# A change to a kernel

A Trainium2 kernel in Tile. Each change is traced through the code before it is run; then its result is given, and at the end why.

## The inputs

From the reference program:

~~~python
D_MODEL = 2048
BATCH = 1
SEQ = 256
DEPTH = 1
MLA_HEADS = 16
MLA_Q_RANK = 512
MLA_KV_RANK = 256
MLA_NOPE_DIM = 128
MLA_ROPE_DIM = 64
MLA_V_DIM = 128
ROPE_THETA = 10000.0
SWA_Q_HEADS = 32
SWA_KV_HEADS = 4
SWA_HEAD_DIM = 64
SWA_GROUP = SWA_Q_HEADS // SWA_KV_HEADS
WINDOW = 128
BLOCK = 128
REL_BUCKETS = 32
REL_MAX_DIST = 128
D_FF = 5632
CONV_WIDTH = 3
N_BRANCHES = 2
EPS = 1e-6
MLA_WIDTH = MLA_HEADS * MLA_V_DIM
SWA_WIDTH = SWA_Q_HEADS * SWA_HEAD_DIM
SWA_KV_WIDTH = SWA_KV_HEADS * SWA_HEAD_DIM
IN_SPLITS = (MLA_Q_RANK, MLA_KV_RANK, MLA_ROPE_DIM, SWA_WIDTH, SWA_KV_WIDTH, SWA_KV_WIDTH, N_BRANCHES * D_MODEL)
IN_COLS = MLA_Q_RANK + MLA_KV_RANK + MLA_ROPE_DIM + SWA_WIDTH + 2 * SWA_KV_WIDTH + N_BRANCHES * D_MODEL
HEAD_DIM = 128
GRID_W = 64
Q_BLOCK = 128
A_Q_HEADS = 8
A_KV_HEADS = 2
A_GROUP = A_Q_HEADS // A_KV_HEADS
B_HEADS = 8
WIN_ROWS_MAX = 8
WIN_COLS = 16
A_WIDTH = A_Q_HEADS * HEAD_DIM
B_WIDTH = B_HEADS * HEAD_DIM
D_FF_2 = 4 * D_MODEL
def setup_inputs(seed=0):
    out = dict(first_inputs(seed))
    for name, value in second_inputs(seed + 1).items():
        if name != "x":
            out[name + "_2"] = value
    return out
def setup_inputs(seed=0):
    import zlib
    import numpy as np
    out = dict(_drawn_inputs(seed))
    spreads = {}
    factors = {'ffn_conv_b': 8.0,
     'q_norm_2': 8.0,
     'k_norm_2': 8.0,
     'pre_ple_norm_2': 7.006,
     'post_ple_norm_2': 2.73,
     'rel_pos_bias_2': 6.293}
    for name, (base, spread) in spreads.items():
        noise = np.random.default_rng([zlib.crc32(name.encode()), seed]).standard_normal(out[name].shape)
        drawn = base * np.exp(spread * noise) if base else spread * noise
        out[name] = __import__('jax').numpy.asarray(drawn.astype(out[name].dtype))
    for name, factor in factors.items():
        out[name] = (out[name] * factor).astype(out[name].dtype)
    return out
~~~

## The kernel

This version passes the check below. Parts that the changes do not touch are left out, as marked.

~~~python
import math
from contextlib import ExitStack
import numpy as np
import concourse.bass as bass
import concourse.tile as tile
from concourse import mybir
from concourse._compat import with_exitstack
F32 = mybir.dt.float32
F32R = mybir.dt.float32r
I32 = mybir.dt.int32
AF = mybir.ActivationFunctionType
ALU = mybir.AluOpType
AX = mybir.AxisListType
P = 128
T = 256
D = 2048
NEG = -1.0e30
POOL = True
WARM = 0
EPS = 1e-6
GRID_W = 64
def _wst(w):
    k, n = w.shape
    kt, nt = k // P, n // P
    a = w.reshape(kt, P, nt, P).transpose(2, 1, 0, 3)
    if kt >= 8:
        return a.reshape(nt, P, kt // 8, 8 * P).transpose(0, 2, 1, 3).reshape(-1, P, 8 * P)
    g = 8 // kt
    return a.reshape(nt // g, g, P, kt * P).transpose(0, 2, 1, 3).reshape(-1, P, 8 * P)
def _act(w, nw, kp):
    k, n = w.shape
    a = w.reshape(k // P // kp, kp, P, n // nw, nw).transpose(3, 0, 2, 1, 4)
    return a.reshape(-1, P, kp * nw)
_SWA_PERM = [h for i in range(8) for h in (i, 8 + i)] + [h for i in range(8) for h in (16 + i, 24 + i)]
def _layout(inp):
# ... lines 36 to 63 left out
    up = f["ffn_w_up"][0].reshape(D, 2, 44, P).transpose(0, 2, 1, 3).reshape(D, 2 * 5632)
# ... lines 65 to 93 left out
    o["c_t5m"] = np.tile(np.where(valid, 0.0, NEG).astype(np.float32), (32, 1))
# ... lines 95 to 102 left out
    C = np.concatenate([np.cos(row), np.cos(row), np.cos(col), np.cos(col)], 1)
    S = np.concatenate([-np.sin(row), np.sin(row), -np.sin(col), np.sin(col)], 1)
# ... lines 105 to 109 left out
    o["c_win"] = np.tile(win, (1, 4))
    return {k: np.ascontiguousarray(v) for k, v in o.items()}
@with_exitstack
def two_blocks(ctx: ExitStack, tc: tile.TileContext, a, out):
    nc = tc.nc
    big = ctx.enter_context(tc.tile_pool(name="big", bufs=1))
    wp = ctx.enter_context(tc.tile_pool(name="wp", bufs=3))
    cst = ctx.enter_context(tc.tile_pool(name="cst", bufs=1))
    wk = ctx.enter_context(tc.tile_pool(name="wk", bufs=2))
    sm = ctx.enter_context(tc.tile_pool(name="sm", bufs=5))
    pmm = ctx.enter_context(tc.tile_pool(name="pmm", bufs=4, space=bass.MemoryType.PSUM))
    paux = ctx.enter_context(tc.tile_pool(name="paux", bufs=4, space=bass.MemoryType.PSUM))
    dr = ctx.enter_context(tc.tile_pool(name="dr", bufs=1, space=bass.MemoryType.DRAM))
    def tT(name, dt=F32R):
        return big.tile([P, 2, 16, T], dt, tag="T", name=name, bufs=3)
    def tA(name, shape=(P, 2, D)):
        return big.tile(list(shape), F32, tag="A", name=name, bufs=2)
    def tQ(name, shape=(P, D), dt=F32):
        return big.tile(list(shape), dt, tag="Q", name=name, bufs=2)
    def tS(name, shape, dt=F32):
        return big.tile(list(shape), dt, tag="S", name=name, bufs=2)
    def mm_ps(name):
        return pmm.tile([P, 512], F32, tag="mm", name=name)
    def aux_ps(name):
        return paux.tile([P, 512], F32, tag="aux", name=name)
    def small(n, name):
        return sm.tile([P, n], F32, tag=f"sm{n}", name=name)
    ident = cst.tile([P, P], F32, tag="ident", name="ident")
    nc.gpsimd.dma_start(out=ident, in_=a["c_ident"])
    def piece(ap, n, pool=False):
        st = wp.tile([P, n], F32, tag="wst", name="wst")
        nc.sync.dma_start(out=st, in_=ap)
        hi = wp.tile([P, n], F32R, tag="whi", name="whi")
        lo = wp.tile([P, n], F32R, tag="wlo", name="wlo")
        nc.scalar.copy(hi, st)
        (nc.gpsimd if pool else nc.vector).tensor_tensor(out=lo, in0=st, in1=hi.bitcast(F32), op=ALU.subtract)
        return hi, lo
    def wst_first(name, kt, xT, evac):
        xh, xl = xT
        ps = [mm_ps(f"ps_{name}_f{i}") for i in range(4)]
        for g in range(kt // 2):
            hi, lo = piece(a[name + "_f"][g], 8 * P, POOL)
            for j in range(2):
                k = 2 * g + j
                for i in range(4):
                    o = (j * 4 + i) * P
                    wh, wl = hi[:, o:o + P], lo[:, o:o + P]
                    nc.tensor.matmul(ps[i][:, :T], lhsT=wh, rhs=xh[:, k], start=k == 0, stop=False)
                    nc.tensor.matmul(ps[i][:, :T], lhsT=wl, rhs=xh[:, k], start=False, stop=False)
                    nc.tensor.matmul(ps[i][:, :T], lhsT=wh, rhs=xl[:, k], start=False, stop=k == kt - 1)
        for i in range(4):
            evac(i, ps[i][:, :T])
    def wst_tiles(name, tiles, kt, xT, evac, base=0):
        xh, xl = xT
        if kt >= 8:
            for i in tiles:
                ps = mm_ps(f"ps_{name}{i}")
                for h in range(kt // 8):
                    hi, lo = piece(a[name][(i - base) * (kt // 8) + h], 8 * P)
                    for k in range(8):
                        kk = h * 8 + k
                        wh, wl = hi[:, k * P:(k + 1) * P], lo[:, k * P:(k + 1) * P]
                        nc.tensor.matmul(ps[:, :T], lhsT=wh, rhs=xh[:, kk], start=kk == 0, stop=False)
                        nc.tensor.matmul(ps[:, :T], lhsT=wh, rhs=xl[:, kk], start=False, stop=False)
                        nc.tensor.matmul(ps[:, :T], lhsT=wl, rhs=xh[:, kk], start=False, stop=kk == kt - 1)
                evac(i, ps[:, :T])
                yield
        else:
            g = 8 // kt
            for pc in range(len(tiles) // g):
                hi, lo = piece(a[name][pc], 8 * P)
                for j in range(g):
                    i = pc * g + j
                    ps = mm_ps(f"ps_{name}{i}")
                    for k in range(kt):
                        o = (j * kt + k) * P
                        wh, wl = hi[:, o:o + P], lo[:, o:o + P]
                        nc.tensor.matmul(ps[:, :T], lhsT=wh, rhs=xh[:, k], start=k == 0, stop=False)
                        nc.tensor.matmul(ps[:, :T], lhsT=wh, rhs=xl[:, k], start=False, stop=False)
                        nc.tensor.matmul(ps[:, :T], lhsT=wl, rhs=xh[:, k], start=False, stop=k == kt - 1)
                    evac(i, ps[:, :T])
                    yield
    def act_panels(name, panels, nw, kp, kt, k0, k1, xT, evac, koff=0):
        xh, xl = xT
        for pn in panels:
            ps = [mm_ps(f"ps_{name}{pn}_{t}") for t in range(2)]
            for g in range(k0 // kp, k1 // kp):
                hi, lo = piece(a[name][pn * (kt // kp) + g], kp * nw)
                jt = [(j, t) for j in range(kp) for t in range(2)]
                if (g + 1) * kp == k1:
                    jt.sort(key=lambda v: v[1])
                for j, t in jt:
                    k = g * kp + j
                    wh, wl = hi[:, j * nw:(j + 1) * nw], lo[:, j * nw:(j + 1) * nw]
                    if True:
                        sh, sl = xh[:, k - koff, t * P:(t + 1) * P], xl[:, k - koff, t * P:(t + 1) * P]
                        nc.tensor.matmul(ps[t][:, :nw], lhsT=sh, rhs=wh, start=k == k0, stop=False)
                        nc.tensor.matmul(ps[t][:, :nw], lhsT=sh, rhs=wl, start=False, stop=False)
                        nc.tensor.matmul(ps[t][:, :nw], lhsT=sl, rhs=wh, start=False, stop=k == k1 - 1)
            for t in range(2):
                evac(pn, t, ps[t][:, :nw])
            yield
    def act_first(panels, kt, xT):
        xh, xl = xT
        ps = [[mm_ps(f"ps_{name}{pn}_{t}") for t in range(2)] for name, pn, _, _ in panels]
        for g in range(kt // 2):
            for (name, pn, nw, _), pst in zip(panels, ps):
                hi, lo = piece(a[name][pn * (kt // 2) + g], 2 * nw, POOL)
                for j in range(2):
                    k = 2 * g + j
                    wh, wl = hi[:, j * nw:(j + 1) * nw], lo[:, j * nw:(j + 1) * nw]
                    for t in range(2):
                        sh, sl = xh[:, k, t * P:(t + 1) * P], xl[:, k, t * P:(t + 1) * P]
                        nc.tensor.matmul(pst[t][:, :nw], lhsT=sh, rhs=wh, start=k == 0, stop=False)
                        nc.tensor.matmul(pst[t][:, :nw], lhsT=sh, rhs=wl, start=False, stop=False)
                        nc.tensor.matmul(pst[t][:, :nw], lhsT=sl, rhs=wh, start=False, stop=k == kt - 1)
        for (_, pn, nw, evac), pst in zip(panels, ps):
            for t in range(2):
                evac(pn, t, pst[t][:, :nw])
    def run(gen):
        for _ in gen:
            pass
    def weave(main, filler, per):
        fl = iter(filler)
        acc = 0.0
        for _ in main:
            acc += per
            while acc >= 1:
                next(fl, None)
                acc -= 1
        for _ in fl:
            pass
    def rsqrt(ss, n, cols, out=None):
        v = small(cols, "v")
        y = small(cols, "y") if out is None else out
        t = small(cols, "t")
        u = small(cols, "u")
        nc.vector.tensor_scalar(out=v, in0=ss, scalar1=1.0 / n, scalar2=EPS, op0=ALU.mult, op1=ALU.add)
        nc.vector.tensor_scalar(out=y.bitcast(I32), in0=v.bitcast(I32), scalar1=-0.5, scalar2=1597463007.0,
                                op0=ALU.mult, op1=ALU.add)
        nc.vector.tensor_scalar(out=u, in0=v, scalar1=-0.5, scalar2=None, op0=ALU.mult)
        for it in range(3):
            if cols <= 2:
                for c in range(cols):
                    s = slice(c, c + 1)
                    nc.vector.scalar_tensor_tensor(out=t[:, s], in0=y[:, s], scalar=y[:, s], in1=u[:, s],
                                                   op0=ALU.mult, op1=ALU.mult)
            else:
                nc.vector.tensor_tensor(out=t, in0=y, in1=y, op=ALU.mult)
                nc.vector.tensor_tensor(out=t, in0=t, in1=u, op=ALU.mult)
            nc.vector.scalar_tensor_tensor(out=y, in0=t, scalar=1.5, in1=y, op0=ALU.add, op1=ALU.mult)
        return y
    def gain(name, n=D):
        g = tQ(f"g_{name}", (P, n))
        nc.gpsimd.dma_start(out=g, in_=a[name].partition_broadcast(P))
        return g
    def split_to(hi, lo, src):
        nc.scalar.copy(hi, src)
        nc.vector.tensor_tensor(out=lo, in0=src, in1=hi.bitcast(F32), op=ALU.subtract)
    def transpose_split(src, n, hiT, loT, t):
        for g in range(0, n, 4):
            m = min(4, n - g)
            tp = aux_ps("tp")
            for j in range(m):
                nc.tensor.transpose(tp[:, j * P:(j + 1) * P], src[:, (g + j) * P:(g + j + 1) * P], ident)
            v = tp[:, :m * P].rearrange("p (j q) -> p j q", j=m)
            split_to(hiT[:, g:g + m, t * P:(t + 1) * P], loT[:, g:g + m, t * P:(t + 1) * P], v)
    def scaled_split(hT, k, src, g):
        nc.scalar.activation(hT[:, 0, k], src, AF.Copy, scale=g)
        nc.vector.scalar_tensor_tensor(out=hT[:, 1, k], in0=src, scalar=g, in1=hT[:, 0, k].bitcast(F32),
                                       op0=ALU.mult, op1=ALU.subtract)
    def row_stats(x, bc=True):
        ss = cst.tile([P, 2, 4], F32, tag="ss", name="ssx", bufs=2)
        for t in range(2):
            for c in range(4):
                junk = wk.tile([P, 512], F32, tag="p", name="junk", bufs=3)
                nc.scalar.activation(junk, x[:, t, c * 512:(c + 1) * 512], AF.Square, accum_out=ss[:, t, c:c + 1])
        s2 = small(2, "s2")
        nc.vector.tensor_reduce(out=s2, in_=ss, axis=AX.X, op=ALU.add)
        r = cst.tile([P, 2], F32, tag="r", name="r", bufs=2)
        rsqrt(s2, D, 2, out=r)
        if not bc:
            return r, None
        rp = aux_ps("rp")
        for t in range(2):
            nc.tensor.matmul(rp[:, t * P:(t + 1) * P], lhsT=r[:, t:t + 1].to_broadcast([P, P]), rhs=ident,
                             start=True, stop=True)
        R = tQ("R", (P, T))
        nc.vector.tensor_copy(R, rp[:, :T])
        return r, R
    def residual(x, y, ss, gi=None, hT=None):
        if WARM:
            warm()
        s2 = small(2, "s2")
        nc.vector.tensor_reduce(out=s2, in_=ss, axis=AX.X, op=ALU.add)
        r = small(2, "r2")
        rsqrt(s2, D, 2, out=r)
        for c in range(8):
            sl = slice(c * 256, (c + 1) * 256)
            for t in range(2):
                nc.vector.scalar_tensor_tensor(out=x[:, t, sl], in0=y[:, t, sl], scalar=r[:, t:t + 1],
                                               in1=x[:, t, sl], op0=ALU.mult, op1=ALU.add)
            if hT is not None:
                tp = aux_ps("tp")
                for k in range(2):
                    for t in range(2):
                        nc.tensor.transpose(tp[:, k * T + t * P:k * T + (t + 1) * P],
                                            x[:, t, (2 * c + k) * P:(2 * c + k + 1) * P], ident)
                for k in range(2):
                    kt = 2 * c + k
                    scaled_split(hT, kt, tp[:, k * T:(k + 1) * T], gpre[:, gi, kt:kt + 1])
    def warm():
        ps = aux_ps("warm")
        for i in range(WARM):
            nc.tensor.matmul(ps, lhsT=ident, rhs=wz, start=True, stop=True)
    def stats(tag):
        return cst.tile([P, 2, 4], F32, tag="ss", name=f"ss{tag}", bufs=2)
    gpre = cst.tile([P, 5, 16], F32, tag="gpre", name="gpre")
    nc.scalar.dma_start(out=gpre, in_=a["g_pre"])
    xT = tA("xT", (P, 16, T))
    x = tA("x")
    hT = tT("hT")
    hp = (hT[:, 0], hT[:, 1])
    for c in range(8):
        nc.scalar.dma_start(out=xT[:, 2 * c:2 * c + 2], in_=a["xT"][:, 2 * c:2 * c + 2])
        for k in (2 * c, 2 * c + 1):
            scaled_split(hT, k, xT[:, k], gpre[:, 0, k:k + 1])
    for t in range(2):
        nc.gpsimd.dma_start(out=x[:, t], in_=a["x"][t * P:(t + 1) * P, :])
    r1, R1 = row_stats(x)
    causal = cst.tile([P, T], F32, tag="mask", name="causal")
    nc.gpsimd.dma_start(out=causal, in_=a["c_causal"])
    rk = cst.tile([P, 2, T], F32, tag="tab", name="rk")
    rope = rk[:, 0].rearrange("p (t c d) -> p t c d", t=2, c=2)
    krT = rk[:, 1]
    nc.gpsimd.dma_start(out=rope, in_=a["c_rope"])
    relt = wk.tile([32, 32], F32, tag="p", name="relt", bufs=3)
    nc.gpsimd.dma_start(out=relt, in_=a["rel_table"])
    t5 = wk.tile([32, 384], F32, tag="p", name="t5", bufs=3)
    nc.gpsimd.dma_start(out=t5, in_=a["c_t5"])
    t5m = wk.tile([32, 384], F32, tag="pT", name="t5m")
# ... lines 351 to 353 left out
    bsb = wk.tile([32, 384], F32, tag="bias", name="bsb")
    nc.vector.tensor_tensor(out=bsb, in0=bps[:32, :384], in1=t5m, op=ALU.add)
    bdr = dr.tile([32, 384], F32, name="bdr")
    nc.gpsimd.dma_start(out=bdr, in_=bsb)
    sink = cst.tile([P, 32], F32, tag="sink", name="sink")
    nc.gpsimd.dma_start(out=sink, in_=a["swa_sinks"].partition_broadcast(P))
    nsink = cst.tile([P, 32], F32, tag="nsink", name="nsink")
# ... lines 361 to 363 left out
    def latent_norm(ps, n, gt, dst, t):
        junk = wk.tile([P, 512], F32, tag="p", name="junk", bufs=3)
        ss = small(1, "s1")
        nc.scalar.activation(junk[:, :n], ps, AF.Square, scale=r1[:, t:t + 1], accum_out=ss)
        r = rsqrt(ss, n, 1)
        nc.vector.tensor_tensor(out=r, in0=r, in1=r1[:, t:t + 1], op=ALU.mult)
        cn = wk.tile([P, 512], F32, tag="pT", name="cn")
        nc.vector.scalar_tensor_tensor(out=cn[:, :n], in0=ps, scalar=r, in1=gt, op0=ALU.mult, op1=ALU.mult)
        transpose_split(cn, n // P, dst[:, 0], dst[:, 1], t)
    gq = wk.tile([P, 512], F32, tag="bias", name="gq")
    nc.gpsimd.dma_start(out=gq, in_=a["mla_q_norm"].partition_broadcast(P))
    gkv = wk.tile([P, 256], F32, tag="bias", name="gkv")
    nc.gpsimd.dma_start(out=gkv, in_=a["mla_kv_norm"].partition_broadcast(P))
    def ev_cq(pn, t, ps):
        latent_norm(ps, 512, gq, cqT, t)
    def ev_ckv(pn, t, ps):
        latent_norm(ps[:, :256], 256, gkv, ckvT, t)
        kr = wk.tile([P, 64], F32, tag="bias", name="kr")
        nc.scalar.activation(kr, ps[:, 256:320], AF.Copy, scale=r1[:, t:t + 1])
        t1 = wk.tile([P, 2, 64], F32, tag="p", name="kr1", bufs=3)
        t2 = wk.tile([P, 2, 64], F32, tag="pT", name="kr2")
# ... lines 385 to 389 left out
        tp = aux_ps("krtp")
# ... lines 391 to 393 left out
    def rev(v):
        return v.rearrange("p (b q) -> p b q", b=2)[:, :, ::-1]
    def fwd(v):
        return v.rearrange("p (b q) -> p b q", b=2)
    qs = tA("qs", (P, 16, T))
    kvs = tS("kvs", (P, 2, 2, T))
    def ev_ks(i, ps):
        nc.vector.tensor_tensor(out=kvs[:, 0, i], in0=ps, in1=R1, op=ALU.mult)
    def ev_vs(pn, t, ps):
        nc.scalar.activation(kvs[:, 1, t], ps, AF.Copy, scale=r1[:, t:t + 1])
    def ev_qs(i, ps):
        nc.vector.scalar_tensor_tensor(out=rev(qs[:, i]), in0=fwd(ps), scalar=0.125, in1=fwd(R1),
                                       op0=ALU.mult, op1=ALU.mult)
# ... lines 407 to 410 left out
    def ev_gate(i, ps):
        nc.vector.tensor_tensor(out=gT[:, i], in0=ps, in1=R1, op=ALU.mult)
    def swa():
        st = {}
        def scores(i):
            bt = wk.tile([P, 2, T], F32, tag="bias", name="bt")
# ... lines 417 to 424 left out
            for e in range(2):
# ... lines 426 to 431 left out
                p = wk.tile([P, 512], F32, tag="p", name="p", bufs=3)
# ... lines 433 to 455 left out
        def pv(i):
            pp = st.pop(i)
            po_ = aux_ps("pv")
            for e in range(2):
# ... lines 460 to 462 left out
                pT = wk.tile([P, 512], F32, tag="pT", name="pT")
# ... lines 464 to 491 left out
    def ev_qn(i, ps):
        nc.scalar.copy(qn[:, i], ps)
    def ev_kn(i, ps):
        nc.vector.tensor_copy(kn[:, i], ps)
    def ev_va(pn, t, ps):
        nc.scalar.copy(va[:, t, pn * 512:(pn + 1) * 512], ps)
    def ev_qr(pn, t, ps):
        t1 = wk.tile([P, 8, 64], F32, tag="p", name="qr1", bufs=3)
        t2 = wk.tile([P, 8, 64], F32, tag="pT", name="qr2")
# ... lines 501 to 503 left out
        s1 = rope[:, t, 1, 32:].unsqueeze(1).to_broadcast([P, 8, 32])
# ... lines 505 to 509 left out
        tp = aux_ps("qrtp")
# ... lines 511 to 520 left out
    def mla():
        st = {}
        def scores(h):
# ... lines 524 to 530 left out
            p = wk.tile([P, 512], F32, tag="p", name="p", bufs=3)
# ... lines 532 to 543 left out
        def pv(h):
            p = st.pop(h)
            tp = aux_ps("ptp")
            for j in range(3):
                nc.tensor.transpose(tp[:, j * P:(j + 1) * P], p[:, j * P:(j + 1) * P], ident)
            pT = wk.tile([P, 512], F32, tag="pT", name="pT")
            nc.scalar.copy(pT[:, :384], tp[:, :384])
            po = aux_ps("pv")
            nc.tensor.matmul(po[:, 0:256], lhsT=va[:, 0, h * P:(h + 1) * P], rhs=pT[:, 0:256], start=True, stop=False)
            nc.tensor.matmul(po[:, 128:256], lhsT=va[:, 1, h * P:(h + 1) * P], rhs=pT[:, 256:384],
                             start=False, stop=True)
            nc.vector.tensor_copy(qn[:, h], po[:, :T])
# ... lines 556 to 561 left out
    def ev_swa(i, ps):
        nc.vector.tensor_tensor(out=gT[:, 16 + i], in0=ps, in1=gT[:, 16 + i], op=ALU.mult)
# ... lines 564 to 567 left out
    mT = tT("mT")
    def ev_mla(i, ps):
        m = wk.tile([P, T], F32, tag="p", name="m", bufs=3)
        nc.vector.tensor_tensor(out=m, in0=ps, in1=gT[:, i], op=ALU.mult)
        nc.gpsimd.tensor_tensor(out=m, in0=m, in1=gT[:, 16 + i], op=ALU.add)
        split_to(mT[:, 0, i], mT[:, 1, i], m)
# ... lines 574 to 578 left out
    ss = stats("a")
    def make_ev(y, ss, g, acc, last):
        def ev(pn, t, ps):
            sl = slice(pn * 512, (pn + 1) * 512)
            if not last:
                if acc:
                    nc.vector.tensor_tensor(out=y[:, t, sl], in0=ps, in1=y[:, t, sl], op=ALU.add)
                else:
                    nc.scalar.copy(y[:, t, sl], ps)
                return
            junk = wk.tile([P, 512], F32, tag="p", name="junk", bufs=3)
            if acc:
                nc.vector.tensor_tensor(out=y[:, t, sl], in0=ps, in1=y[:, t, sl], op=ALU.add)
                nc.scalar.activation(junk, y[:, t, sl], AF.Square, accum_out=ss[:, t, pn:pn + 1])
                nc.gpsimd.tensor_tensor(out=y[:, t, sl], in0=y[:, t, sl], in1=g[:, sl], op=ALU.mult)
            else:
                nc.scalar.activation(junk, ps, AF.Square, accum_out=ss[:, t, pn:pn + 1])
                nc.vector.tensor_tensor(out=y[:, t, sl], in0=ps, in1=g[:, sl], op=ALU.mult)
        return ev
    g = gain("norm_mix_post")
    run(act_panels("w_out", range(4), 512, 2, 16, 0, 16, (mT[:, 0], mT[:, 1]), make_ev(y, ss, g, False, True)))
    hT = tT("hT2")
    residual(x, y, ss, 1, hT)
    r2, R2 = row_stats(x)
    hp = (hT[:, 0], hT[:, 1])
    cw = cst.tile([P, 3, 44], F32, tag="cw", name="cw")
    nc.gpsimd.dma_start(out=cw, in_=a["conv_w"])
    cb = cst.tile([P, 44], F32, tag="cb", name="cb")
    nc.gpsimd.dma_start(out=cb, in_=a["conv_b"])
    y = tA("yf")
    ss = stats("b")
    g = gain("norm_ffn_post")
    def ffn_up(blk, gt, base):
        hold = {}
        def ev(i, ps):
            j = i // 2
            if i % 2 == 0:
                av = wk.tile([P, T], F32, tag="pT", name="av")
                nc.vector.tensor_tensor(out=av, in0=ps, in1=R2, op=ALU.mult)
                c = wk.tile([P, T], F32, tag="p", name="c", bufs=3)
                nc.scalar.activation(c, av, AF.Identity, bias=cb[:, j:j + 1], scale=cw[:, 2, j:j + 1])
                nc.vector.scalar_tensor_tensor(out=c[:, 1:], in0=av[:, :T - 1], scalar=cw[:, 1, j:j + 1],
                                               in1=c[:, 1:], op0=ALU.mult, op1=ALU.add)
                nc.vector.scalar_tensor_tensor(out=c[:, 2:], in0=av[:, :T - 2], scalar=cw[:, 0, j:j + 1],
                                               in1=c[:, 2:], op0=ALU.mult, op1=ALU.add)
                nc.scalar.activation(c, c, AF.Gelu_apprx_tanh)
                nc.gpsimd.tensor_tensor(out=c, in0=c, in1=R2, op=ALU.mult)
                hold[j] = c
            else:
                c = hold.pop(j)
                nc.vector.tensor_tensor(out=c, in0=ps, in1=c, op=ALU.mult)
                split_to(gt[:, 0, j - base], gt[:, 1, j - base], c)
        lo = 2 * blk[0]
        if lo == 0:
            wst_first("w_up", 16, hp, ev)
            lo = 4
        run(wst_tiles("w_up", range(lo, 2 * blk[1]), 16, hp, ev, base=4))
    def down(name, kt, blk, gt, first, last):
        run(act_panels(name, range(4), 512, 2, kt, blk[0], blk[1], (gt[:, 0], gt[:, 1]),
                       make_ev(y, ss, g, not first, last), koff=blk[0]))
    def blocked_ffn(blocks, up, dn_name, kt):
        gts = {}
        for b, blk in enumerate(blocks):
            gts[b] = tT("gb")
            up(blk, gts[b], blk[0])
            if b >= 1:
                down(dn_name, kt, blocks[b - 1], gts.pop(b - 1), b == 1, False)
        b = len(blocks) - 1
        down(dn_name, kt, blocks[b], gts.pop(b), False, True)
    blocked_ffn([(0, 16), (16, 32), (32, 44)], ffn_up, "w_down", 44)
    hT = tT("hT3")
    residual(x, y, ss, 2, hT)
    r3, R3 = row_stats(x)
    hp = (hT[:, 0], hT[:, 1])
    win = cst.tile([P, T], F32, tag="mask", name="win")
    nc.gpsimd.dma_start(out=win, in_=a["c_win"])
    axial = cst.tile([P, 2, 2, P], F32, tag="tab", name="axial")
    nc.gpsimd.dma_start(out=axial, in_=a["c_axial"])
    gqk = tS("gqk", (P, 2, P))
    nc.gpsimd.dma_start(out=gqk[:, 0], in_=a["q_norm_2"].partition_broadcast(P))
# ... lines 659 to 664 left out
    ssq = cst.tile([P, 2, 10], F32, tag="ssq", name="ssq")
    def ev_qkva(pn, t, ps):
# ... lines 667 to 671 left out
        junk = wk.tile([P, 512], F32, tag="p", name="junk", bufs=3)
# ... lines 673 to 680 left out
    def rope_a(t):
# ... lines 682 to 686 left out
        for h0, nh in ((0, 4), (4, 4), (8, 2)):
            v = rv[:, h0:h0 + nh]
            t1 = wk.tile([P, 4, P], F32, tag="p", name="ra1", bufs=3)
            t2 = wk.tile([P, 4, P], F32, tag="pT", name="ra2")
# ... lines 691 to 699 left out
            for j in range(nh):
                nc.tensor.transpose(tp[:, j * P:(j + 1) * P], t1[:, j], ident)
            nc.scalar.copy(qka[:, h0:h0 + nh, t * P:(t + 1) * P],
                           tp[:, :nh * P].rearrange("p (j q) -> p j q", j=nh))
    act_first([("w_qkva", 0, 512, ev_qkva), ("w_qkva", 1, 512, ev_qkva)], 16, hp)
    run(act_panels("w_qkva", [2], 512, 2, 16, 0, 16, hp, ev_qkva))
    def ev_qkb(i, ps):
        if i < 8:
            nc.vector.scalar_tensor_tensor(out=rev(qb[:, i]), in0=fwd(ps), scalar=hsc, in1=fwd(R3),
                                           op0=ALU.mult, op1=ALU.mult)
        else:
            nc.vector.tensor_tensor(out=kb[:, i - 8], in0=ps, in1=R3, op=ALU.mult)
    def ev_vb(pn, t, ps):
        nc.scalar.activation(vb[:, t, pn * 512:(pn + 1) * 512], ps, AF.Copy, scale=r3[:, t:t + 1])
    oT = tT("oT")
    def attend(h, q, k, v, bias, dst):
# ... lines 716 to 718 left out
        p = wk.tile([P, 2, T], F32, tag="p", name="p", bufs=3)
# ... lines 720 to 737 left out
        tp = aux_ps("ptp")
        for kt in range(2):
            for b in range(2):
                nc.tensor.transpose(tp[:, (kt * 2 + b) * P:(kt * 2 + b + 1) * P], p[:, b, kt * P:(kt + 1) * P], ident)
        pT = wk.tile([P, 2, T], F32, tag="pT", name="pT")
        nc.scalar.copy(pT.rearrange("p a q -> p (a q)"), tp)
        po = aux_ps("pv")
        for kt in range(2):
# ... lines 746 to 751 left out
    def pipeline(gens):
        prev = None
        for gn in gens:
            next(gn)
            if prev is not None:
                next(prev)
            prev = gn
            yield
        next(prev)
        yield
    def att_a():
        return pipeline(attend(h, qka[:, h], qka[:, 8 + h // 4], lambda t, h=h: vaa[:, t, (h // 4) * P:(h // 4 + 1) * P],
                               None, h) for h in range(8))
    def win_bias(h):
        bt = wk.tile([P, 2, T], F32, tag="bias", name="wb")
        W = 127
        for b in range(2):
            for r in range(2):
                src = bass.AP(tensor=a["rpb"].tensor, offset=h * 15 * W + (6 - 2 * b + r) * W,
                              ap=[[1, 64], [W, 4], [1, 64]])
                nc.gpsimd.dma_start(out=bt[r * 64:(r + 1) * 64, b].rearrange("p (a c) -> p a c", a=4), in_=src)
            nc.gpsimd.tensor_tensor(out=bt[:, b], in0=bt[:, b], in1=win, op=ALU.add)
        return bt
    def att_b():
        return pipeline(attend(h, qb[:, h], kb[:, h], lambda t, h=h: vb[:, t, h * P:(h + 1) * P],
                               win_bias(h), 8 + h) for h in range(8))
# ... lines 778 to 780 left out
    ss = stats("c")
    op = (oT[:, 0], oT[:, 1])
    weave(att_b(), act_panels("w_o_2", range(4), 512, 2, 16, 0, 8, op, make_ev(y, ss, None, False, False)), 0.5)
    g = gain("post_mix_norm_2")
    run(act_panels("w_o_2", range(4), 512, 2, 16, 8, 16, op, make_ev(y, ss, g, True, True)))
    hT = tT("hT4")
    residual(x, y, ss, 3, hT)
    r4, R4 = row_stats(x)
    hp = (hT[:, 0], hT[:, 1])
    y = tA("yp")
    ss = stats("d")
    g = gain("post_mlp_norm_2")
    def mlp_up(blk, gt, base):
        def ev(i, ps):
            r = wk.tile([P, T], F32, tag="p", name="r", bufs=3)
            nc.vector.scalar_tensor_tensor(out=r, in0=ps, scalar=0.0, in1=R4, op0=ALU.max, op1=ALU.mult)
            nc.vector.tensor_tensor(out=r, in0=r, in1=r, op=ALU.mult)
            split_to(gt[:, 0, i - base], gt[:, 1, i - base], r)
        lo = blk[0]
        if lo == 0:
            wst_first("w_up_2", 16, hp, ev)
            lo = 4
        run(wst_tiles("w_up_2", range(lo, blk[1]), 16, hp, ev, base=4))
    blocked_ffn([(0, 16), (16, 32), (32, 48), (48, 64)], mlp_up, "w_down_2", 64)
    e = tT("e", F32).rearrange("p a b q -> p (a b q)")[:, :2 * D].rearrange("p (t d) -> p t d", t=2)
    pst = tS("pst", (P, 2, T))
    nc.gpsimd.dma_start(out=pst, in_=a["pT"])
    psp = tS("psp", (P, 2, 2, T), F32R)
    split_to(psp[:, 0], psp[:, 1], pst)
    def ev_pp(pn, t, ps):
        nc.vector.tensor_copy(e[:, t, pn * 512:(pn + 1) * 512], ps)
    run(act_panels("w_pp", range(4), 512, 2, 2, 0, 2, (psp[:, 0], psp[:, 1]), ev_pp))
    hT = tT("hT5")
    residual(x, y, ss, 4, hT)
    r5, _ = row_stats(x, False)
    hp = (hT[:, 0], hT[:, 1])
    ss = stats("e")
    g = gain("post_ple_norm_2")
    def ev_pg(pn, t, ps):
        sl = slice(pn * 512, (pn + 1) * 512)
        s = wk.tile([P, 512], F32, tag="p", name="s", bufs=3)
        nc.scalar.activation(s, ps, AF.Sigmoid, scale=r5[:, t:t + 1])
        nc.vector.tensor_tensor(out=e[:, t, sl], in0=e[:, t, sl], in1=s, op=ALU.mult)
        nc.scalar.activation(s, e[:, t, sl], AF.Square, accum_out=ss[:, t, pn:pn + 1])
        nc.gpsimd.tensor_tensor(out=e[:, t, sl], in0=e[:, t, sl], in1=g[:, sl], op=ALU.mult)
    act_first([("w_pg", 0, 512, ev_pg), ("w_pg", 1, 512, ev_pg)], 16, hp)
    run(act_panels("w_pg", range(2, 4), 512, 2, 16, 0, 16, hp, ev_pg))
    residual(x, e, ss)
    for t in range(2):
        nc.sync.dma_start(out=out[t * P:(t + 1) * P, :], in_=x[:, t])
def kernel(**inputs):
    import concourse.bacc as _bacc
    from concourse.bass_utils import run_bass_kernel_spmd as _run
    data = _layout(inputs)
    nc = _bacc.Bacc("TRN2", target_bir_lowering=False, num_devices=1)
    arrays, aps = {}, {}
    for name, v in data.items():
        arrays[f"in_{name}_dram"] = v
        aps[name] = nc.dram_tensor(f"in_{name}_dram", v.shape, mybir.dt.from_np(v.dtype), kind="ExternalInput").ap()
    out = nc.dram_tensor("out_0_dram", (T, D), F32, kind="ExternalOutput").ap()
    with tile.TileContext(nc, schedule_with_timeline_sim=True) as tc:
        two_blocks(tc, aps, out)
    r = _run(nc, [arrays], core_ids=[0])
    return r.results[0]["out_0_dram"].reshape(1, T, D)
~~~

## The check

Each version is built for the chip and then run in the instruction-level simulator with its race detector on. The run must end, and the outputs must be finite and agree with the reference within bounds. A version can fail by a data race, a semaphore race, a deadlock, NaN or inf, wrong values, a read of memory that it has not written, or a refusal by the build. The simulator fills memory that was never written with NaN and refuses most reads of bytes that still belong to an earlier tile. Tile gives a tile its slot at its first write; tiles of one tag take their slots in the order in which the code first writes them, while other ready work may be reordered; a deadlock over slots is found when the kernel is built. The race detector takes semaphore waits and drains, with what follows from them, as order. Queue order serves between TensorE's matmuls and transposes, except in the row-tile case below; on another engine it does not order a compute instruction's write after an earlier compute instruction's read, whatever the distance. It also counts as data races, when nothing orders them, two engines on one PSUM bank and 32-partition quadrant, reads included; two matmuls from different row tiles of one tiling mode into one bank and quadrant; and two Pool instructions in which different Q7 cores both read or both write the same 16 partitions, the cores being counted from each operand's start partition. A wait on an engine's compute instruction covers its earlier compute instructions. Most reads of SBUF or PSUM bytes last written under another tensor's name are refused, padding included.

## Change 1, to the kernel above

~~~diff
--- before.py
+++ after.py
@@ -15,8 +15,6 @@
 T = 256
 D = 2048
 NEG = -1.0e30
-POOL = True
-WARM = 0
 EPS = 1e-6
 GRID_W = 64
 def _wst(w):
@@ -116,7 +114,7 @@
     wp = ctx.enter_context(tc.tile_pool(name="wp", bufs=3))
     cst = ctx.enter_context(tc.tile_pool(name="cst", bufs=1))
     wk = ctx.enter_context(tc.tile_pool(name="wk", bufs=2))
-    sm = ctx.enter_context(tc.tile_pool(name="sm", bufs=5))
+    sm = ctx.enter_context(tc.tile_pool(name="sm", bufs=4))
     pmm = ctx.enter_context(tc.tile_pool(name="pmm", bufs=4, space=bass.MemoryType.PSUM))
     paux = ctx.enter_context(tc.tile_pool(name="paux", bufs=4, space=bass.MemoryType.PSUM))
     dr = ctx.enter_context(tc.tile_pool(name="dr", bufs=1, space=bass.MemoryType.DRAM))
@@ -136,29 +134,99 @@
         return sm.tile([P, n], F32, tag=f"sm{n}", name=name)
     ident = cst.tile([P, P], F32, tag="ident", name="ident")
     nc.gpsimd.dma_start(out=ident, in_=a["c_ident"])
-    def piece(ap, n, pool=False):
+    def piece(ap, n, pool=False, into=None):
         st = wp.tile([P, n], F32, tag="wst", name="wst")
         nc.sync.dma_start(out=st, in_=ap)
-        hi = wp.tile([P, n], F32R, tag="whi", name="whi")
-        lo = wp.tile([P, n], F32R, tag="wlo", name="wlo")
+        if into is None:
+            hi = wp.tile([P, n], F32R, tag="whi", name="whi")
+            lo = wp.tile([P, n], F32R, tag="wlo", name="wlo")
+        else:
+            hi, lo = into[:, 0, :n], into[:, 1, :n]
         nc.scalar.copy(hi, st)
         (nc.gpsimd if pool else nc.vector).tensor_tensor(out=lo, in0=st, in1=hi.bitcast(F32), op=ALU.subtract)
         return hi, lo
+    def hold():
+        t = tT("hold").rearrange("p a b q -> p (a b q)").rearrange("p (g s n) -> p g s n", g=4, s=2)
+        return [t[:, g] for g in range(4)]
+    def after(later, earlier):
+        tc.add_manual_dep(later.ins, earlier.ins.name,
+                          mybir.DependencyInfo(mybir.DependencyClass.NoSync, mybir.DependencyReason.DATA),
+                          reason="issue order")
     def wst_first(name, kt, xT, evac):
         xh, xl = xT
         ps = [mm_ps(f"ps_{name}_f{i}") for i in range(4)]
-        for g in range(kt // 2):
-            hi, lo = piece(a[name + "_f"][g], 8 * P, POOL)
+        for i in range(4):
+            nc.tensor.matmul(ps[i][:, :T], lhsT=zero[:, :1].to_broadcast([1, P]),
+                             rhs=zero.unsqueeze(1).to_broadcast([1, P, 2]), start=True, stop=False)
+        w = {}
+        end = []
+        def load(g, into=None):
+            w[g] = piece(a[name + "_f"][g], 8 * P, True, into)
+        def mm(g, t):
+            hi, lo = w[g]
+            sl = slice(t * P, (t + 1) * P)
             for j in range(2):
                 k = 2 * g + j
                 for i in range(4):
                     o = (j * 4 + i) * P
                     wh, wl = hi[:, o:o + P], lo[:, o:o + P]
-                    nc.tensor.matmul(ps[i][:, :T], lhsT=wh, rhs=xh[:, k], start=k == 0, stop=False)
-                    nc.tensor.matmul(ps[i][:, :T], lhsT=wl, rhs=xh[:, k], start=False, stop=False)
-                    nc.tensor.matmul(ps[i][:, :T], lhsT=wh, rhs=xl[:, k], start=False, stop=k == kt - 1)
-        for i in range(4):
-            evac(i, ps[i][:, :T])
+                    nc.tensor.matmul(ps[i][:, sl], lhsT=wh, rhs=xh[:, k, sl], start=False, stop=False)
+                    nc.tensor.matmul(ps[i][:, sl], lhsT=wl, rhs=xh[:, k, sl], start=False, stop=False)
+                    m = nc.tensor.matmul(ps[i][:, sl], lhsT=wh, rhs=xl[:, k, sl], start=False,
+                                         stop=k == kt - 1 and t == 1)
+                    if k == kt - 1:
+                        if t == 0:
+                            end.append(m)
+                        else:
+                            after(m, end[i])
+        def done():
+            for i in range(4):
+                evac(i, ps[i][:, :T])
+        return load, mm, done
+    def act_head(name, pn, nw, kt, xT, evac):
+        xh, xl = xT
+        ps = [mm_ps(f"ps_{name}{pn}_{t}") for t in range(2)]
+        w = {}
+        def load(g, into=None):
+            w[g] = piece(a[name][pn * (kt // 2) + g], 2 * nw, True, into)
+        def mm(g, t):
+            hi, lo = w[g]
+            sl = slice(t * P, (t + 1) * P)
+            for j in range(2):
+                k = 2 * g + j
+                wh, wl = hi[:, j * nw:(j + 1) * nw], lo[:, j * nw:(j + 1) * nw]
+                sh, sx = xh[:, k, sl], xl[:, k, sl]
+                nc.tensor.matmul(ps[t][:, :nw], lhsT=sh, rhs=wh, start=k == 0, stop=False)
+                nc.tensor.matmul(ps[t][:, :nw], lhsT=sh, rhs=wl, start=False, stop=False)
+                nc.tensor.matmul(ps[t][:, :nw], lhsT=sx, rhs=wh, start=False, stop=k == kt - 1)
+        def done():
+            for t in range(2):
+                evac(pn, t, ps[t][:, :nw])
+        return load, mm, done
+    def act_tail(name, pn, nw, kp, kt, k0, k1, xT, koff, room, lag=3):
+        xh, xl = xT
+        ps = [mm_ps(f"ps_{name}{pn}_{t}") for t in range(2)]
+        w = {}
+        gs = list(range(k0 // kp, k1 // kp))
+        seq = [(g, t) for g in gs[:-lag] for t in range(2)] + [(g, 0) for g in gs[-lag:]] + [None] + \
+            [(g, 1) for g in gs[-lag:]]
+        for q in seq:
+            if q is None:
+                yield 0, ps[0][:, :nw]
+                continue
+            g, t = q
+            if t == 0:
+                i = g - gs[-lag]
+                w[g] = piece(a[name][pn * (kt // kp) + g], kp * nw, False, room[i] if i >= 0 else None)
+            hi, lo = w[g]
+            for j in range(kp):
+                k = g * kp + j
+                wh, wl = hi[:, j * nw:(j + 1) * nw], lo[:, j * nw:(j + 1) * nw]
+                sh, sl = xh[:, k - koff, t * P:(t + 1) * P], xl[:, k - koff, t * P:(t + 1) * P]
+                nc.tensor.matmul(ps[t][:, :nw], lhsT=sh, rhs=wh, start=k == k0, stop=False)
+                nc.tensor.matmul(ps[t][:, :nw], lhsT=sh, rhs=wl, start=False, stop=False)
+                nc.tensor.matmul(ps[t][:, :nw], lhsT=sl, rhs=wh, start=False, stop=k == k1 - 1)
+        yield 1, ps[1][:, :nw]
     def wst_tiles(name, tiles, kt, xT, evac, base=0):
         xh, xl = xT
         if kt >= 8:
@@ -214,7 +282,7 @@
         ps = [[mm_ps(f"ps_{name}{pn}_{t}") for t in range(2)] for name, pn, _, _ in panels]
         for g in range(kt // 2):
             for (name, pn, nw, _), pst in zip(panels, ps):
-                hi, lo = piece(a[name][pn * (kt // 2) + g], 2 * nw, POOL)
+                hi, lo = piece(a[name][pn * (kt // 2) + g], 2 * nw, True)
                 for j in range(2):
                     k = 2 * g + j
                     wh, wl = hi[:, j * nw:(j + 1) * nw], lo[:, j * nw:(j + 1) * nw]
@@ -278,12 +346,11 @@
         nc.scalar.activation(hT[:, 0, k], src, AF.Copy, scale=g)
         nc.vector.scalar_tensor_tensor(out=hT[:, 1, k], in0=src, scalar=g, in1=hT[:, 0, k].bitcast(F32),
                                        op0=ALU.mult, op1=ALU.subtract)
-    def row_stats(x, bc=True):
-        ss = cst.tile([P, 2, 4], F32, tag="ss", name="ssx", bufs=2)
-        for t in range(2):
-            for c in range(4):
-                junk = wk.tile([P, 512], F32, tag="p", name="junk", bufs=3)
-                nc.scalar.activation(junk, x[:, t, c * 512:(c + 1) * 512], AF.Square, accum_out=ss[:, t, c:c + 1])
+    def row_squares(x, ss, t):
+        for c in range(4):
+            junk = wk.tile([P, 512], F32, tag="p", name="junk", bufs=3)
+            nc.scalar.activation(junk, x[:, t, c * 512:(c + 1) * 512], AF.Square, accum_out=ss[:, t, c:c + 1])
+    def row_stats(ss, bc=True):
         s2 = small(2, "s2")
         nc.vector.tensor_reduce(out=s2, in_=ss, axis=AX.X, op=ALU.add)
         r = cst.tile([P, 2], F32, tag="r", name="r", bufs=2)
@@ -298,32 +365,98 @@
         nc.vector.tensor_copy(R, rp[:, :T])
         return r, R
     def residual(x, y, ss, gi=None, hT=None):
-        if WARM:
-            warm()
-        s2 = small(2, "s2")
-        nc.vector.tensor_reduce(out=s2, in_=ss, axis=AX.X, op=ALU.add)
-        r = small(2, "r2")
-        rsqrt(s2, D, 2, out=r)
-        for c in range(8):
+        r = {}
+        def norm(t):
+            s1 = small(1, "s1")
+            nc.vector.tensor_reduce(out=s1, in_=ss[:, t], axis=AX.X, op=ALU.add)
+            r[t] = cst.tile([P, 1], F32, tag="rt", name="rt", bufs=4)
+            rsqrt(s1, D, 1, out=r[t])
+        def update(t, c):
             sl = slice(c * 256, (c + 1) * 256)
-            for t in range(2):
-                nc.vector.scalar_tensor_tensor(out=x[:, t, sl], in0=y[:, t, sl], scalar=r[:, t:t + 1],
-                                               in1=x[:, t, sl], op0=ALU.mult, op1=ALU.add)
+            nc.vector.scalar_tensor_tensor(out=x[:, t, sl], in0=y[:, t, sl], scalar=r[t], in1=x[:, t, sl],
+                                           op0=ALU.mult, op1=ALU.add)
             if hT is not None:
                 tp = aux_ps("tp")
                 for k in range(2):
-                    for t in range(2):
-                        nc.tensor.transpose(tp[:, k * T + t * P:k * T + (t + 1) * P],
-                                            x[:, t, (2 * c + k) * P:(2 * c + k + 1) * P], ident)
+                    nc.tensor.transpose(tp[:, k * P:(k + 1) * P], x[:, t, (2 * c + k) * P:(2 * c + k + 1) * P], ident)
                 for k in range(2):
                     kt = 2 * c + k
-                    scaled_split(hT, kt, tp[:, k * T:(k + 1) * T], gpre[:, gi, kt:kt + 1])
-    def warm():
-        ps = aux_ps("warm")
-        for i in range(WARM):
-            nc.tensor.matmul(ps, lhsT=ident, rhs=wz, start=True, stop=True)
+                    scaled_split(hT[:, :, :, t * P:(t + 1) * P], kt, tp[:, k * P:(k + 1) * P],
+                                 gpre[:, gi, kt:kt + 1])
+        return norm, update
+    edr = dr.tile([4, 2, P, 512], F32, name="edr")
+    def embed(pn, room):
+        pst = tS("pst", (P, 2, T))
+        nc.gpsimd.dma_start(out=pst, in_=a["pT"])
+        psp = tS("psp", (P, 2, 2, T), F32R)
+        split_to(psp[:, 0], psp[:, 1], pst)
+        hi, lo = piece(a["w_pp"][pn], 1024, True, room)
+        ps = [mm_ps(f"ps_pp{pn}_{t}") for t in range(2)]
+        def mm():
+            for t in range(2):
+                for k in range(2):
+                    wh, wl = hi[:, k * 512:(k + 1) * 512], lo[:, k * 512:(k + 1) * 512]
+                    sh, sl = psp[:, 0, k, t * P:(t + 1) * P], psp[:, 1, k, t * P:(t + 1) * P]
+                    nc.tensor.matmul(ps[t], lhsT=sh, rhs=wh, start=k == 0, stop=False)
+                    nc.tensor.matmul(ps[t], lhsT=sh, rhs=wl, start=False, stop=False)
+                    nc.tensor.matmul(ps[t], lhsT=sl, rhs=wh, start=False, stop=k == 1)
+        def done():
+            for t in range(2):
+                e = wk.tile([P, 512], F32, tag="pT", name="pe")
+                nc.scalar.copy(e, ps[t])
+                nc.gpsimd.dma_start(out=edr[pn, t], in_=e)
+        return mm, done
+    def boundary(tail, ev, pn_e, res, head, x, bc=True):
+        norm, update = res
+        name, pn, nw, kp, kt, k0, k1, xT, koff = tail
+        room = hold()
+        it = act_tail(name, pn, nw, kp, kt, k0, k1, xT, koff, room)
+        t, ps = next(it)
+        emm, edone = embed(pn_e, room[3])
+        ev(pn, t, ps)
+        norm(0)
+        for c in range(4):
+            update(0, c)
+        t, ps = next(it)
+        load, mm, done = head()
+        for g in range(3):
+            load(g)
+        emm()
+        ev(pn, t, ps)
+        norm(1)
+        edone()
+        room = hold()
+        ss = cst.tile([P, 2, 4], F32, tag="ss", name="ssx", bufs=2)
+        mm(0, 0)
+        update(0, 4)
+        update(1, 0)
+        mm(1, 0)
+        update(0, 5)
+        update(1, 1)
+        load(3, room[0])
+        mm(2, 0)
+        mm(0, 1)
+        for g in range(3, 8):
+            if g < 5:
+                update(0, g + 3)
+            update(1, g - 1)
+            if g == 7:
+                update(1, 7)
+            if g < 7:
+                load(g + 1, room[g - 2] if g < 6 else None)
+            mm(g, 0)
+            mm(g - 2, 1)
+            if g == 5:
+                row_squares(x, ss, 0)
+        mm(6, 1)
+        mm(7, 1)
+        row_squares(x, ss, 1)
+        r, R = row_stats(ss, bc)
+        return r, R, done
     def stats(tag):
         return cst.tile([P, 2, 4], F32, tag="ss", name=f"ss{tag}", bufs=2)
+    zero = cst.tile([1, 2], F32R, tag="zero", name="zero")
+    nc.vector.tensor_tensor(out=zero, in0=ident[:1, :2], in1=ident[:1, :2], op=ALU.subtract)
     gpre = cst.tile([P, 5, 16], F32, tag="gpre", name="gpre")
     nc.scalar.dma_start(out=gpre, in_=a["g_pre"])
     xT = tA("xT", (P, 16, T))
@@ -336,7 +469,10 @@
             scaled_split(hT, k, xT[:, k], gpre[:, 0, k:k + 1])
     for t in range(2):
         nc.gpsimd.dma_start(out=x[:, t], in_=a["x"][t * P:(t + 1) * P, :])
-    r1, R1 = row_stats(x)
+    ss1 = stats("x")
+    for t in range(2):
+        row_squares(x, ss1, t)
+    r1, R1 = row_stats(ss1)
     causal = cst.tile([P, T], F32, tag="mask", name="causal")
     nc.gpsimd.dma_start(out=causal, in_=a["c_causal"])
     rk = cst.tile([P, 2, T], F32, tag="tab", name="rk")
@@ -596,11 +732,14 @@
                 nc.vector.tensor_tensor(out=y[:, t, sl], in0=ps, in1=g[:, sl], op=ALU.mult)
         return ev
     g = gain("norm_mix_post")
-    run(act_panels("w_out", range(4), 512, 2, 16, 0, 16, (mT[:, 0], mT[:, 1]), make_ev(y, ss, g, False, True)))
+    ev = make_ev(y, ss, g, False, True)
+    mp = (mT[:, 0], mT[:, 1])
+    run(act_panels("w_out", range(3), 512, 2, 16, 0, 16, mp, ev))
     hT = tT("hT2")
-    residual(x, y, ss, 1, hT)
-    r2, R2 = row_stats(x)
     hp = (hT[:, 0], hT[:, 1])
+    up_ev = {}
+    r2, R2, up_done = boundary(("w_out", 3, 512, 2, 16, 0, 16, mp, 0), ev, 0, residual(x, y, ss, 1, hT),
+                               lambda: wst_first("w_up", 16, hp, lambda i, ps: up_ev[0](i, ps)), x)
     cw = cst.tile([P, 3, 44], F32, tag="cw", name="cw")
     nc.gpsimd.dma_start(out=cw, in_=a["conv_w"])
     cb = cst.tile([P, 44], F32, tag="cb", name="cb")
@@ -630,26 +769,30 @@
                 split_to(gt[:, 0, j - base], gt[:, 1, j - base], c)
         lo = 2 * blk[0]
         if lo == 0:
-            wst_first("w_up", 16, hp, ev)
+            up_ev[0] = ev
+            up_done()
             lo = 4
         run(wst_tiles("w_up", range(lo, 2 * blk[1]), 16, hp, ev, base=4))
-    def down(name, kt, blk, gt, first, last):
-        run(act_panels(name, range(4), 512, 2, kt, blk[0], blk[1], (gt[:, 0], gt[:, 1]),
-                       make_ev(y, ss, g, not first, last), koff=blk[0]))
-    def blocked_ffn(blocks, up, dn_name, kt):
+    def down(name, kt, blk, gt, y, ss, g, first, last):
+        ev = make_ev(y, ss, g, not first, last)
+        gp = (gt[:, 0], gt[:, 1])
+        run(act_panels(name, range(3 if last else 4), 512, 2, kt, blk[0], blk[1], gp, ev, koff=blk[0]))
+        return (name, 3, 512, 2, kt, blk[0], blk[1], gp, blk[0]), ev
+    def blocked_ffn(blocks, up, dn_name, kt, y, ss, g):
         gts = {}
         for b, blk in enumerate(blocks):
             gts[b] = tT("gb")
             up(blk, gts[b], blk[0])
             if b >= 1:
-                down(dn_name, kt, blocks[b - 1], gts.pop(b - 1), b == 1, False)
+                down(dn_name, kt, blocks[b - 1], gts.pop(b - 1), y, ss, g, b == 1, False)
         b = len(blocks) - 1
-        down(dn_name, kt, blocks[b], gts.pop(b), False, True)
-    blocked_ffn([(0, 16), (16, 32), (32, 44)], ffn_up, "w_down", 44)
+        return down(dn_name, kt, blocks[b], gts.pop(b), y, ss, g, False, True)
+    tail, ev = blocked_ffn([(0, 16), (16, 32), (32, 44)], ffn_up, "w_down", 44, y, ss, g)
     hT = tT("hT3")
-    residual(x, y, ss, 2, hT)
-    r3, R3 = row_stats(x)
     hp = (hT[:, 0], hT[:, 1])
+    qkva_ev = {}
+    r3, R3, qkva_done = boundary(tail, ev, 1, residual(x, y, ss, 2, hT),
+                                 lambda: act_head("w_qkva", 0, 512, 16, hp, lambda *v: qkva_ev[0](*v)), x)
     win = cst.tile([P, T], F32, tag="mask", name="win")
     nc.gpsimd.dma_start(out=win, in_=a["c_win"])
     axial = cst.tile([P, 2, 2, P], F32, tag="tab", name="axial")
@@ -701,8 +844,9 @@
                 nc.tensor.transpose(tp[:, j * P:(j + 1) * P], t1[:, j], ident)
             nc.scalar.copy(qka[:, h0:h0 + nh, t * P:(t + 1) * P],
                            tp[:, :nh * P].rearrange("p (j q) -> p j q", j=nh))
-    act_first([("w_qkva", 0, 512, ev_qkva), ("w_qkva", 1, 512, ev_qkva)], 16, hp)
-    run(act_panels("w_qkva", [2], 512, 2, 16, 0, 16, hp, ev_qkva))
+    qkva_ev[0] = ev_qkva
+    qkva_done()
+    run(act_panels("w_qkva", [1, 2], 512, 2, 16, 0, 16, hp, ev_qkva))
     def ev_qkb(i, ps):
         if i < 8:
             nc.vector.scalar_tensor_tensor(out=rev(qb[:, i]), in0=fwd(ps), scalar=hsc, in1=fwd(R3),
@@ -782,11 +926,13 @@
     op = (oT[:, 0], oT[:, 1])
     weave(att_b(), act_panels("w_o_2", range(4), 512, 2, 16, 0, 8, op, make_ev(y, ss, None, False, False)), 0.5)
     g = gain("post_mix_norm_2")
-    run(act_panels("w_o_2", range(4), 512, 2, 16, 8, 16, op, make_ev(y, ss, g, True, True)))
+    ev = make_ev(y, ss, g, True, True)
+    run(act_panels("w_o_2", range(3), 512, 2, 16, 8, 16, op, ev))
     hT = tT("hT4")
-    residual(x, y, ss, 3, hT)
-    r4, R4 = row_stats(x)
     hp = (hT[:, 0], hT[:, 1])
+    up_ev = {}
+    r4, R4, up_done = boundary(("w_o_2", 3, 512, 2, 16, 8, 16, op, 0), ev, 2, residual(x, y, ss, 3, hT),
+                               lambda: wst_first("w_up_2", 16, hp, lambda i, ps: up_ev[0](i, ps)), x)
     y = tA("yp")
     ss = stats("d")
     g = gain("post_mlp_norm_2")
@@ -798,22 +944,20 @@
             split_to(gt[:, 0, i - base], gt[:, 1, i - base], r)
         lo = blk[0]
         if lo == 0:
-            wst_first("w_up_2", 16, hp, ev)
+            up_ev[0] = ev
+            up_done()
             lo = 4
         run(wst_tiles("w_up_2", range(lo, blk[1]), 16, hp, ev, base=4))
-    blocked_ffn([(0, 16), (16, 32), (32, 48), (48, 64)], mlp_up, "w_down_2", 64)
+    tail, ev = blocked_ffn([(0, 16), (16, 32), (32, 48), (48, 64)], mlp_up, "w_down_2", 64, y, ss, g)
+    hT = tT("hT5")
+    hp = (hT[:, 0], hT[:, 1])
+    pg_ev = {}
+    r5, _, pg_done = boundary(tail, ev, 3, residual(x, y, ss, 4, hT),
+                              lambda: act_head("w_pg", 0, 512, 16, hp, lambda *v: pg_ev[0](*v)), x, False)
     e = tT("e", F32).rearrange("p a b q -> p (a b q)")[:, :2 * D].rearrange("p (t d) -> p t d", t=2)
-    pst = tS("pst", (P, 2, T))
-    nc.gpsimd.dma_start(out=pst, in_=a["pT"])
-    psp = tS("psp", (P, 2, 2, T), F32R)
-    split_to(psp[:, 0], psp[:, 1], pst)
-    def ev_pp(pn, t, ps):
-        nc.vector.tensor_copy(e[:, t, pn * 512:(pn + 1) * 512], ps)
-    run(act_panels("w_pp", range(4), 512, 2, 2, 0, 2, (psp[:, 0], psp[:, 1]), ev_pp))
-    hT = tT("hT5")
-    residual(x, y, ss, 4, hT)
-    r5, _ = row_stats(x, False)
-    hp = (hT[:, 0], hT[:, 1])
+    for pn in range(4):
+        for t in range(2):
+            nc.gpsimd.dma_start(out=e[:, t, pn * 512:(pn + 1) * 512], in_=edr[pn, t])
     ss = stats("e")
     g = gain("post_ple_norm_2")
     def ev_pg(pn, t, ps):
@@ -823,11 +967,18 @@
         nc.vector.tensor_tensor(out=e[:, t, sl], in0=e[:, t, sl], in1=s, op=ALU.mult)
         nc.scalar.activation(s, e[:, t, sl], AF.Square, accum_out=ss[:, t, pn:pn + 1])
         nc.gpsimd.tensor_tensor(out=e[:, t, sl], in0=e[:, t, sl], in1=g[:, sl], op=ALU.mult)
-    act_first([("w_pg", 0, 512, ev_pg), ("w_pg", 1, 512, ev_pg)], 16, hp)
-    run(act_panels("w_pg", range(2, 4), 512, 2, 16, 0, 16, hp, ev_pg))
-    residual(x, e, ss)
-    for t in range(2):
-        nc.sync.dma_start(out=out[t * P:(t + 1) * P, :], in_=x[:, t])
+    pg_ev[0] = ev_pg
+    pg_done()
+    run(act_panels("w_pg", [1, 2], 512, 2, 16, 0, 16, hp, ev_pg))
+    norm, update = residual(x, e, ss)
+    for t, ps in act_tail("w_pg", 3, 512, 2, 16, 0, 16, hp, 0, hold()):
+        ev_pg(3, t, ps)
+        norm(t)
+        for c in range(8):
+            update(t, c)
+            if c % 2:
+                sl = slice((c - 1) * 256, (c + 1) * 256)
+                nc.sync.dma_start(out=out[t * P:(t + 1) * P, sl], in_=x[:, t, sl])
 def kernel(**inputs):
     import concourse.bacc as _bacc
     from concourse.bass_utils import run_bass_kernel_spmd as _run
~~~

### Trace

1. Hunks in order.
- Constants `POOL`, `WARM` removed; `sm` bufs 5 to 4 (tags sm1, sm2 and others).
- `piece` gains `into`; `hold()` is a tag "T" tile (bufs 3) cut into 4 rooms of [P,2,1024]; `after` adds a NoSync edge.
- `wst_first`: four zeroing matmuls into tag "mm" banks, then load/mm/done closures on column halves.
- New `act_head`, `act_tail`: two "mm" tiles each.
- `act_first`: `True` for `POOL`.
- `row_stats` split into `row_squares` and `row_stats(ss)`.
- `residual` returns per-t `norm` (tag "rt", bufs 4; sm1) and `update` (tag "aux").
- `edr` in DRAM; `embed` (tags S, pT, two "mm"); `boundary` (two holds, tag "ss"); `zero` [1,2] F32R.
- Four call sites use `boundary`; `e` is filled from `edr`; final panel through `act_tail`, output in 512-column DMAs.

2. Zeroing matmul shapes. `lhsT=zero[:, :1].to_broadcast([1, P])` gives K=1, M=128. `rhs=zero.unsqueeze(1).to_broadcast([1, P, 2])` holds 256 elements, and the output `ps[i][:, :T]` has 256 columns. `zero` is written by `ident - ident` on VectorE before any read. The Trainium skill page "PSUM — Partial Sum Buffer" states that `first_mm` clears the bits of the bank over the written quadrants and that a write sets them for its columns. So columns 0..255 hold 0 with bits set on 128 partitions, and both halves then accumulate with `start=False`. The values are sound. Whether a step-0 float32r moving operand with K=1 is accepted, the Trainium skill does not say; this stays an open build risk.

3. Could a `start=False` matmul run before the zeroing one? Both write `ps[i]` columns that overlap, so Tile has a write-after-write edge. The K=1 operand starts at partition 0, tile row 0, as do the full matmuls; no second row tile of one mode writes that bank. `end` is appended for i=0..3 at g=7, j=1, t=0 in `mm(7, 0)`, which precedes `mm(7, 1)`, so `end[i]` exists.

4. Tag "mm", 4 slots, boundary 1. Tail tiles A0, A1 are written first. `embed` declares E0, E1 without a write. `next(it)` completes A1. `head()` writes zeros into W0..W3; `emm()` then writes E0, E1. First-write order: A0, A1, W0, W1, W2, W3, E0, E1. W0, W1 take the two free slots, W2 takes A0's after `ev(pn,0)`, W3 takes A1's after `ev(pn,1)`. That evacuation needs only ScalarE and VectorE work on A1, so W3 gets its slot.

5. E0 now needs a slot while W0..W3 hold all four. W tiles are released only by `up_done()`, after `mm(7, 1)`. So `emm` runs only after the whole head, if it may be deferred. What does the head need that E0 holds back? `emm` reads `hi, lo` in `room[3]` of the first hold, H1, so H1 stays live until `emm` runs.

6. Tag "T", 3 slots, boundary 1. Live: `mT` (read by the tail), H1, `hT2`. Declared order is mT, hT2, H1, and first writes are mT, H1 (piece g=5 of the tail), hT2 (`update(0, 0)`). The second `room = hold()`, H2, is first written by `load(3, room[0])`. It takes `mT`'s slot once the tail's last matmul ends. That does not wait on E0. Live then: H1, hT2, H2, three slots. `load(4..6)` go to H2 rooms 1..3 (g=3,4,5 give `room[1]`,`room[2]`,`room[3]`), `load(7)` to whi/wlo. Whether other T tiles are live here rests on lines left out (564 to 578); not guessed.

7. whi/wlo, 3 slots: loads 0,1,2 fill them; load 7 waits for w[0], last read by `mm(0, 1)`, which needs `update(1, 0)` and `norm(1)`, not E0. Closed.

8. The evacuation of W. `up_done()` calls `ev(i, ps)` of `ffn_up`. For i=0: `av = wk.tile(tag="pT")`, written from W0. Tag "pT" has 2 slots, and `edone()` declares two tiles `e = wk.tile([P, 512], F32, tag="pT", name="pe")`, written by `nc.scalar.copy(e, ps[t])` from E0, E1, earlier in the code than `av`. Tiles of one tag are first written in code order, so `av` comes after both `pe` tiles. The chain: W0 is released after `av` is written; `av` follows `pe`; `pe` reads E0; E0 needs an "mm" slot held by W0..W3.

9. Can W1 or W3 free a slot alone? For i=1: `c = hold.pop(j)` then `tensor_tensor(out=c, in0=ps, in1=c)`; `c` is computed from `av` of i=0. W3 depends likewise on `av` of i=2, and W2 on that `av`. All four W tiles wait on `av`, hence on E0. The cycle is closed on every schedule: E0 waits for a W slot, every W waits for E0.

10. A second cycle on tag "T": odd evacuations write `gt` ("gb"), which needs a T slot among H1, hT2, H2. H2 frees after `mm(6, 1)`, so this one resolves and is no fault.

11. Does the order of step 4 hold? `ps = [mm_ps(...)]` in `embed` precedes `head()`, but a slot is given at first write, and the zero matmuls are traced inside `head()`, before `emm()`. The order stands: W before E.

12. Boundary 3 (`w_up_2`): `mlp_up` uses tag "p" only, and `gb` takes H2's slot, so E0 can be deferred until W0 is evacuated; no cycle from these tags. Boundaries 2 and 4 use `act_head`: order A0, A1, E0, E1, then two head tiles that take A's slots; fine.

13. `sm` at 4: `norm` uses sm1 for s1, v, t, u (y is `rt`), 4 tiles. `latent_norm` uses ss, v, y, u, t: five, but ss dies after v is written and v dies after u, before t. `row_stats`: s2, v, u, t in sm2. Enough.

14. Coverage of `boundary`: `update(0,c)` runs for 0..3, 4, 5, 6, 7; `update(1,c)` for 0, 1, 2..6, 7. `mm(g,0)` follows `update(0,g)`; `mm(g-2,1)` follows `update(1,g-1)`. `edr[pn]` for 0..3 is written before the reads into `e`. Tag "ss" (2 slots): "a" dies after `norm(1)`, `ssx` next. Output slices c=1,3,5,7 cover 0..2048. No fault.

15. Weighing. The slot cycle mm/pT at boundary 1 follows from first-write order in both tags and is certain on every schedule; it would be found when the kernel is built. The step-0 float32r matmul might be refused earlier at trace time, but that is only possible. The forecast is a deadlock.

Verdict before the run: it deadlocks (chance of passing: 10 in 100).

### Result

The version deadlocked.

~~~text
DeadlockException: Deadlock detected!
Tile wb_18731 (needed by I-18732, InstDMACopy from kernel.py::916) is waiting for a slot of tag 'bias' of pool 'wk' (bufs=2); all of that tag's slots are held by wb_18603, wb_18623.
Tile psp_16283 (needed by I-16284, InstTensorCopy from kernel.py::335) is waiting for a slot of tag 'S' of pool 'big' (bufs=2); all of that tag's slots are held by psp_8354, pst_16281.
Tile ps_pp0_0_8361 (needed by I-8457, InstMatmult from kernel.py::400) is waiting for a slot of tag 'mm' of pool 'pmm' (bufs=4); all of that tag's slots are held by ps_w_up_f0_8431, ps_w_up_f1_8432, ps_w_up_f2_8433, ps_w_up_f3_8434.
Tile whi_9169 (needed by I-9171, InstTensorCopy from kernel.py::145) is waiting for a slot of tag 'whi' (without tag= or offset=, a tile's tag is its name) of pool 'wp' (bufs=3); all of that tag's slots are held by whi_9070, whi_9100, whi_9139.
Tile wst_9270 (needed by I-9271, InstDMACopy from kernel.py::139) is waiting for a slot of tag 'wst' (without tag= or offset=, a tile's tag is its name) of pool 'wp' (bufs=3); all of that tag's slots are held by wst_9167, wst_9201, wst_9231.
If the tiles on a line above must be live at the same time, raise bufs= for their tag or give some of them another tag.
  line 992, in kernel: with tile.TileContext(nc, schedule_with_timeline_sim=True) as tc:
~~~

## Trying a fix

Step 9 found this cycle: `ps_pp0_0_8361` is its E0 and `ps_w_up_f0_8431` to `ps_w_up_f3_8434` are W0 to W3, the four holders of tag 'mm'. The held `psp_8354` is the operand of the blocked `emm()`. The repair must write E before W.

~~~diff
--- before.py
+++ after.py
@@ -419,8 +419,8 @@
             update(0, c)
         t, ps = next(it)
+        emm()
         load, mm, done = head()
         for g in range(3):
             load(g)
-        emm()
         ev(pn, t, ps)
         norm(1)
~~~

The first-write order becomes A0, A1, E0, E1, W0 to W3. E takes the free banks; W0 and W1 take A's after `ev`, W2 and W3 take E's after `edone()`, which needs only `pT` slots. `psp` and the first hold then end early. Remaining risks are faults the deadlock hid: accumulation in column halves after the zeroing matmul, the order edge of `after`, or slots in left-out lines. Passing is more likely than not. Chance of passing: 77 in 100.

The patched version passed the check.

The run confirms that the build now orders every instruction and that the check passes; the patched version was not run on a chip. The patch cures the fault and keeps every part of the change. It gives up zeroing W2 before `edone()` has copied at least one E tile, and W3 before it has copied both. "The repair must write E before W" is too strong: by the code, the cycle also rests on the two `pe` tiles coming before `av` in tag `pT`.

## Why change 1 failed

The rule comes from the check's stated slot order: a tile gets its slot at its first write, and tiles of one tag are first written in code order. When all slots of a tag are held, at least one holder must therefore be releasable without a tile queued behind it in that tag, and the dependence may run through the first-write order of another tag. Before the change, the `w_pp` projection ran apart from `wst_first`, so their tiles never competed. The cycle is a real one in the kernel's slot order.

On a chip. The build stops while the instructions are being ordered, so no program exists and nothing reaches a chip.

The trace in hindsight. Steps 4, 5, 8 and 9 decided it and hold, and step 11 gave the right first-write order. The message shows the wait of step 5; the `pT` link of step 8 is not printed in it and rests on the code. The doubt of steps 2 and 15 about the step-0 float32r matmul is settled for the build and simulator, since the patched version keeps those operands; on the chip it is not run. Step 6 rested partly on left-out lines and said so. Step 12's clearance of the `w_up_2` boundary in the failing order is not tested, because the patch reorders that boundary too.

To carry over. When a change adds or moves first writes, such as those of a zeroing matmul, so that tiles come to hold every slot of a tag, list that tag's first writes in code order. Then check whether the release of every holder depends on the tile that waits for a slot, either directly or because a tile of another tag is queued behind one that needs the waiting tile.
